# A change to a kernel

A Trainium2 kernel in Tile. Each change is traced through the code before it is run; then its result is given, and at the end why.

## The inputs

From the reference program:

~~~python
D_MODEL = 2048
BATCH = 1
SEQ = 256
DEPTH = 1
CHUNK = 64
EPS = 1e-6
A_WIDTH = D_MODEL
A_GROUPS = 8
A_GROUP_W = A_WIDTH // A_GROUPS
A_BLOCK = 128
B_HEAD_DIM = 128
B_HEADS = D_MODEL // B_HEAD_DIM
KV_LATENT = D_MODEL // 4
IDX_HEADS = D_MODEL // 128
IDX_DIM = 64
TOPK_MAX = 256
Q_BLOCK = 128
D_FF = ((8 * D_MODEL + 3 * 256 - 1) // (3 * 256)) * 256
SPLIT_SIZES = (2 * A_WIDTH, B_HEADS * B_HEAD_DIM, KV_LATENT, IDX_HEADS * IDX_DIM, IDX_DIM, IDX_HEADS, 2 * D_MODEL)
N_IN = 2 * A_WIDTH + B_HEADS * B_HEAD_DIM + KV_LATENT + IDX_HEADS * IDX_DIM + IDX_DIM + IDX_HEADS + 2 * D_MODEL
kernel_name = "hybrid_gmlp_dsa_block"
_first_inputs = setup_inputs
_narrow_inputs = setup_inputs
~~~

The reference program's inputs, by name, type and shape:

~~~text
x: float32 [1, 256, 2048]
norm1_g: float32 [1, 2048]
w_in: float32 [1, 2048, 11856]
a_ln_g: float32 [1, 2048]
a_ln_b: float32 [1, 2048]
a_w_s: float32 [1, 8, 128, 128]
a_b_s: float32 [1, 8, 128]
kv_norm_g: float32 [1, 512]
w_uk: float32 [1, 512, 16, 128]
w_uv: float32 [1, 512, 16, 128]
w_oa: float32 [1, 2048, 2048]
w_ob: float32 [1, 2048, 2048]
w_out: float32 [1, 2048, 2048]
norm2_g: float32 [1, 2048]
w_ff_gate: float32 [1, 2048, 5632]
w_ff_up: float32 [1, 2048, 5632]
w_ff_down: float32 [1, 5632, 2048]
final_g: float32 [2048]
~~~

## The kernel

This version passes the check below.

~~~python
from contextlib import ExitStack
import concourse.bass as bass
import concourse.tile as tile
from concourse import mybir
from concourse.masks import make_identity
from concourse._compat import with_exitstack
F32 = mybir.dt.float32
F32R = mybir.dt.float32r
BF16 = mybir.dt.bfloat16
I32 = mybir.dt.int32
AF = mybir.ActivationFunctionType
ALU = mybir.AluOpType
AX = mybir.AxisListType
P = 128
T = 256
D = 2048
KT = D // P
CHUNK = 64
EPS = 1e-6
HEADS = 16
LAT = 512
IDXH = 16
IDXD = 64
TOPK = 64
GROUPS = 8
FF = 5632
NFB = FF // 512
KVW = LAT + IDXD + IDXH
NEG = -1.0e38
MARK = -3.0e38
WARM = 8
@with_exitstack
def block_kernel(ctx: ExitStack, tc: tile.TileContext, a, out):
    nc = tc.nc
    const = ctx.enter_context(tc.tile_pool(name="const", bufs=1))
    wp = ctx.enter_context(tc.tile_pool(name="wp", bufs=4))
    tp = ctx.enter_context(tc.tile_pool(name="tp", bufs=24))
    np_ = ctx.enter_context(tc.tile_pool(name="np", bufs=11))
    sp = ctx.enter_context(tc.tile_pool(name="sp", bufs=1))
    acc_p = ctx.enter_context(tc.tile_pool(name="acc", bufs=4, space=bass.MemoryType.PSUM))
    aux_p = ctx.enter_context(tc.tile_pool(name="aux", bufs=4, space=bass.MemoryType.PSUM))
    def t_tile(name, dt=F32R):
        return tp.tile([P, 4, T], dt, tag="T", name=name)
    def n_tile(name):
        return np_.tile([P, 2, 512], F32, tag="N", name=name)
    def acc_tile(name):
        return acc_p.tile([P, 512], F32, tag="acc", name=name)
    def aux_tile(name):
        return aux_p.tile([P, 512], F32, tag="aux", name=name)
    def split(h, l, src, scale=None):
        hf = h.bitcast(F32)
        if scale is None:
            nc.scalar.activation(h, src, AF.Copy)
            nc.vector.tensor_tensor(l, src, hf, op=ALU.subtract)
        else:
            nc.scalar.activation(h, src, AF.Copy, scale=scale)
            nc.vector.scalar_tensor_tensor(l, src, scale, hf, op0=ALU.mult, op1=ALU.subtract)
    def wchunk(src, cols, keep=False):
        raw = wp.tile([P, 1024], F32, tag="raw", name="raw")
        if keep:
            h, l = (t_tile(z).rearrange("p a b -> p (a b)") for z in ("kept_h", "kept_l"))
        else:
            h = wp.tile([P, 1024], F32R, tag="wh", name="wh")
            l = wp.tile([P, 1024], F32R, tag="wl", name="wl")
        nc.sync.dma_start(raw[:, :cols], src)
        split(h[:, :cols], l[:, :cols], raw[:, :cols])
        return h, l
    def mm3(o, lh, ll, rh, rl, start, stop, **kw):
        nc.tensor.matmul(o, lh, rh, start=start, stop=False, **kw)
        nc.tensor.matmul(o, lh, rl, start=False, stop=False, **kw)
        nc.tensor.matmul(o, ll, rh, start=False, stop=stop, **kw)
    def nat_group(w, ks, x, name):
        acc = [acc_tile(f"{name}_{t}") for t in range(2)]
        for c in range(len(ks) // 2):
            wh, wl = wchunk(w[c], 1024)
            for j in range(2):
                i = 2 * c + j
                xh, xl = x(ks[i])
                for t in range(2):
                    s = slice(t * P, (t + 1) * P)
                    mm3(acc[t], xh[:, s], xl[:, s], wh[:, j * 512:(j + 1) * 512],
                        wl[:, j * 512:(j + 1) * 512], i == 0, i == len(ks) - 1)
        return acc
    def tr_group(w, ks, x, name, bank=acc_tile, beside=None):
        acc = [bank(f"{name}_{b}").rearrange("p (c t) -> p c t", c=2) for b in range(2)]
        for c in range(len(ks) // 2):
            wh, wl = wchunk(w[c], 1024)
            for j in range(2):
                i = 2 * c + j
                xh, xl = x(ks[i])
                for ct in range(4):
                    s = slice(j * 512 + ct * P, j * 512 + (ct + 1) * P)
                    o = acc[ct // 2][:, ct % 2, :]
                    last = i == len(ks) - 1
                    nc.tensor.matmul(o, wh[:, s], xh, start=(i == 0 and ct % 2 == 0), stop=False,
                                     skip_group_check=True)
                    nc.tensor.matmul(o, wh[:, s], xl, start=False, stop=False, skip_group_check=True)
                    nc.tensor.matmul(o, wl[:, s], xh, start=False, stop=last, skip_group_check=True)
            if beside is not None:
                beside(c)
        return acc
    def rsqrt(dst, src, mul, add, m, name):
        v = sp.tile([P, m], F32, tag=f"rs_v{m}", name=f"{name}_v", bufs=2)
        y = sp.tile([P, m], F32, tag=f"rs_y{m}", name=f"{name}_y", bufs=2)
        w = sp.tile([P, m], F32, tag=f"rs_w{m}", name=f"{name}_w", bufs=2)
        nc.vector.tensor_scalar(v, src, mul, add, op0=ALU.mult, op1=ALU.add)
        nc.vector.tensor_scalar(y.bitcast(I32), v.bitcast(I32), -0.5, 1597463007.0,
                                op0=ALU.mult, op1=ALU.add)
        for three in (3.0, 12.0, 768.0):
            if m == 1:
                nc.vector.scalar_tensor_tensor(w, y, y, v, op0=ALU.mult, op1=ALU.mult)
            else:
                nc.vector.tensor_tensor(w, y, y, op=ALU.mult)
                nc.vector.tensor_tensor(w, w, v, op=ALU.mult)
            nc.vector.scalar_tensor_tensor(y, w, three, y, op0=ALU.subtract, op1=ALU.mult)
        nc.vector.tensor_scalar(dst, y, -1.0 / 8192.0, None, op0=ALU.mult)
    def transposed(src, name, h, l, scale=None):
        for b in range(2):
            pt = aux_tile(f"{name}_pt{b}").rearrange("p (c t) -> p c t", c=2)
            for c in range(2):
                for t in range(2):
                    ct = 2 * b + c
                    nc.tensor.transpose(pt[:, c, t * P:(t + 1) * P], src[:, t, ct * P:(ct + 1) * P], ident)
            if scale is None:
                split(h[:, 2 * b:2 * b + 2], l[:, 2 * b:2 * b + 2], pt)
            else:
                for c in range(2):
                    ct = 2 * b + c
                    split(h[:, ct], l[:, ct], pt[:, c], scale=scale[:, ct:ct + 1])
    warm = const.tile([P, 512], BF16, name="warm")
    nc.vector.memset(warm, 0.0)
    table = const.tile([P, 1], BF16, name="table")
    nc.scalar.activation(table, warm[:, :1], AF.Copy)
    wps = aux_tile("warm_ps")
    for _ in range(WARM):
        nc.tensor.matmul(wps, warm[:, :P], warm, start=True, stop=True)
    xh_t = [t_tile(f"xh{i}") for i in range(4)]
    xl_t = [t_tile(f"xl{i}") for i in range(4)]
    xr_t = [n_tile(f"xr{i}").rearrange("p a b -> p (a b)").rearrange("p (k t) -> p k t", t=T) for i in range(4)]
    cols = const.tile([P, 44], F32, name="cols")
    g1, g2, gkv, bs = cols[:, 0:16], cols[:, 16:32], cols[:, 32:36], cols[:, 36:44]
    def x_load(k, n):
        nc.sync.dma_start(xr_t[k // 4][:, k % 4:k % 4 + n], a["xT"][:, k:k + n, :])
    def x_split(k):
        i, j = k // 4, k % 4
        split(xh_t[i][:, j], xl_t[i][:, j], xr_t[i][:, j], scale=g1[:, k:k + 1])
    def x_of(k):
        return xh_t[k // 4][:, k % 4], xl_t[k // 4][:, k % 4]
    ident = const.tile([P, P], F32, name="ident")
    make_identity(nc, ident)
    kd_h = sp.tile([P, 2, T], F32R, name="kd_h")
    kd_l = sp.tile([P, 2, T], F32R, name="kd_l")
    nc.gpsimd.memset(kd_h.bitcast(F32), 0.0)
    nc.gpsimd.memset(kd_l.bitcast(F32), 0.0)
    x_nat = a["x"].rearrange("(t p) (n c) -> n p t c", p=P, c=512)
    def sumsq(ss, src, n):
        for t in range(2):
            junk = sp.tile([P, 512], BF16, tag="junk", name="junk")
            nc.scalar.activation(junk, src[:, t], AF.Square, accum_out=ss[:, n, t:t + 1])
    def row_rstd(ss, name):
        s2 = sp.tile([P, 2], F32, name=f"{name}_s2")
        nc.vector.tensor_reduce(s2, ss.rearrange("p n t -> p t n"), axis=AX.X, op=ALU.add)
        r = const.tile([P, 2], F32, name=f"{name}_r")
        rsqrt(r, s2, 1.0 / D, EPS, 2, name)
        return r
    ss1 = sp.tile([P, 4, 2], F32, name="ss1")
    KS = list(range(KT))
    HW = KVW // 2
    kv = [[acc_tile(f"kv{b}{t}") for t in range(2)] for b in range(2)]
    for k in range(KT):
        wh, wl = wchunk(a["w_kv"][k], KVW)
        if k < 2 or k % 2 == 0:
            x_load(k, 1 if k < 2 else 2)
        if k == 0:
            nc.sync.dma_start(cols, a["cols"])
        x_split(k)
        xh, xl = x_of(k)
        for b in range(2):
            for t in range(2):
                s = slice(t * P, (t + 1) * P)
                mm3(kv[b][t][:, :HW], xh[:, s], xl[:, s], wh[:, b * HW:(b + 1) * HW],
                    wl[:, b * HW:(b + 1) * HW], k == 0, k == KT - 1)
    qi = []
    def index_queries(g, bank, beside=None):
        acc = tr_group(a["w_qi"][g], KS, x_of, f"qi{g}", bank, beside)
        h, l = t_tile(f"qih{g}"), t_tile(f"qil{g}")
        for b in range(2):
            split(h[:, 2 * b:2 * b + 2], l[:, 2 * b:2 * b + 2], acc[b])
        qi.append((h, l))
    def x_sums(c):
        if 0 < c < 5:
            xn = n_tile(f"xn{c}")
            nc.sync.dma_start(xn, x_nat[c - 1])
            sumsq(ss1, xn, c - 1)
    index_queries(0, aux_tile, x_sums)
    r1 = row_rstd(ss1, "r1")
    c_n = n_tile("c_n")
    kk = sp.tile([P, 2, 2, IDXD], F32, name="kk")
    wi = sp.tile([P, 2, IDXH], F32, name="wi")
    ssk = sp.tile([P, 2], F32, name="ssk")
    rk = sp.tile([P, 2], F32, name="rk")
    o1 = LAT - HW
    for t in range(2):
        r = r1[:, t:t + 1]
        nc.scalar.activation(c_n[:, t, :HW], kv[0][t][:, :HW], AF.Copy, scale=r)
        nc.scalar.activation(c_n[:, t, HW:], kv[1][t][:, :o1], AF.Copy, scale=r)
        for j in range(2):
            nc.vector.tensor_scalar(kk[:, t, j], kv[1][t][:, o1:o1 + IDXD], r, None, op0=ALU.mult)
        nc.vector.tensor_scalar(wi[:, t], kv[1][t][:, o1 + IDXD:HW], r, r, op0=ALU.mult, op1=ALU.mult)
        junk = sp.tile([P, 512], BF16, tag="junk", name="junk")
        nc.scalar.activation(junk, c_n[:, t], AF.Square, accum_out=ssk[:, t:t + 1])
    pk = aux_tile("pk")
    for t in range(2):
        nc.tensor.transpose(pk[:, t * P:(t + 1) * P], kk[:, t].rearrange("p a b -> p (a b)"), ident)
    for j in range(2):
        s = slice(64 * j, 64 * j + 64)
        split(kd_h[s, j], kd_l[s, j], pk[s, :T])
    rsqrt(rk, ssk, 1.0 / LAT, EPS, 2, "rk")
    for t in range(2):
        nc.vector.tensor_scalar(c_n[:, t], c_n[:, t], rk[:, t:t + 1], None, op0=ALU.mult)
    def c_of(k):
        return cT_h[:, k], cT_l[:, k]
    index_queries(1, acc_tile)
    cT_h, cT_l = t_tile("cT_h"), t_tile("cT_l")
    transposed(c_n, "cT", cT_h, cT_l, scale=gkv)
    score = [sp.tile([P, w], F32, name=f"score{i}") for i, w in enumerate((P, T))]
    def score_pair(hp):
        qh, ql = (z[:, hp % 4] for z in qi[hp // 4])
        for t in range(2):
            w = (t + 1) * P
            ps = aux_tile("lg").rearrange("p (a s) -> p a s", a=2)[:, :, :w]
            s = slice(t * P, (t + 1) * P)
            mm3(ps, qh[:, s], ql[:, s], kd_h[:, :, :w], kd_l[:, :, :w], True, True)
            rl = sp.tile([P, 2, T], F32, tag="z", name="rl", bufs=2)
            nc.scalar.activation(rl[:, :, :w], ps, AF.Relu, scale=(IDXD * IDXH) ** -0.5)
            for j in range(2):
                c = 2 * hp + j
                if c == 0:
                    nc.vector.tensor_scalar(score[t], rl[:, j, :w], wi[:, t, c:c + 1], None, op0=ALU.mult)
                else:
                    nc.vector.scalar_tensor_tensor(score[t], rl[:, j, :w], wi[:, t, c:c + 1], score[t],
                                                   op0=ALU.mult, op1=ALU.add)
    for hp in range(8):
        score_pair(hp)
    keep = sp.tile([P, T + P], F32, name="keep")
    for t in (1, 0):
        w = (t + 1) * P
        nc.vector.memset(score[t][0:CHUNK, w - CHUNK:w], NEG)
        for i in range(TOPK // 8):
            m8 = sp.tile([P, 8], F32, tag="m8", name="m8", bufs=2)
            nc.vector.max(m8, score[t])
            nc.vector.match_replace(score[t], m8, score[t], MARK)
        nc.vector.tensor_scalar(keep[:, :T] if t else keep[:, T:], score[t], 0.5 * (NEG + MARK), -1.0e30,
                                op0=ALU.is_gt, op1=ALU.mult)
    ascale = sp.tile([P, 2], F32, name="ascale")
    for t in range(2):
        nc.vector.tensor_scalar(ascale[:, 1 - t:2 - t], r1[:, t:t + 1], P ** -0.5, None, op0=ALU.mult)
    stats = sp.tile([P, 2, 4, 6], F32, name="stats")
    v_t, u_t = [], []
    def v_group(n):
        acc = nat_group(a["w_z"][4 + n], KS, x_of, f"v{n}")
        v = n_tile(f"v{n}")
        for t in range(2):
            nc.scalar.activation(v[:, t], acc[t], AF.Gelu_apprx_tanh, scale=r1[:, t:t + 1])
            nc.vector.bn_stats(stats[:, t, n], v[:, t])
        v_t.append(v)
    def u_group(n):
        acc = nat_group(a["w_z"][n], KS, x_of, f"u{n}")
        u = n_tile(f"u{n}")
        for t in range(2):
            nc.scalar.activation(u[:, t], acc[t], AF.Gelu_apprx_tanh, scale=r1[:, t:t + 1])
        u_t.append(u)
    for n in range(4):
        v_group(n)
    mv = sp.tile([P, 2, 2], F32, name="mv")
    rv = sp.tile([P, 2], F32, name="rv")
    for t in range(2):
        nc.vector.bn_aggr(mv[:, t], stats[:, t])
    rsqrt(rv, mv[:, :, 1], 1.0, EPS, 2, "rv")
    def layer_norm(n):
        gb = n_tile(f"gb{n}")
        nc.sync.dma_start(gb, a["ln"][n:n + 1].partition_broadcast(P))
        for t in range(2):
            nc.vector.tensor_scalar(v_t[n][:, t], v_t[n][:, t], mv[:, t, 0:1], rv[:, t:t + 1],
                                    op0=ALU.subtract, op1=ALU.mult)
        for j, op in ((0, ALU.mult), (1, ALU.add)):
            nc.vector.tensor_tensor(v_t[n], v_t[n], gb[:, j:j + 1].to_broadcast([P, 2, 512]), op=op)
    yb = []
    def attention(n):
        q = t_tile(f"q{n}", F32)
        acc = tr_group(a["w_q"][n], KS, x_of, f"q{n}")
        for b in range(2):
            nc.vector.tensor_copy(q[:, 2 * b:2 * b + 2], acc[b])
        k = t_tile(f"k{n}", F32)
        acc = tr_group(a["w_uk"][n], list(range(4)), c_of, f"k{n}")
        for b in range(2):
            nc.scalar.activation(k[:, 2 * b:2 * b + 2], acc[b], AF.Copy)
        v = t_tile(f"vv{n}", F32).rearrange("p a b -> p (a b)").rearrange("p (t c) -> p t c", t=2)
        acc = nat_group(a["w_uv"][n], list(range(4)), c_of, f"vv{n}")
        for t in range(2):
            nc.vector.tensor_copy(v[:, t], acc[t])
        yh, yl = t_tile(f"ybh{n}"), t_tile(f"ybl{n}")
        yb.append((yh, yl))
        po = None
        for i in range(4):
            ps = aux_tile("att")
            nc.tensor.matmul(ps[:, :T], q[:, i, P:], k[:, i], start=True, stop=True)
            nc.tensor.matmul(ps[:, T:T + P], q[:, i, :P], k[:, i, :P], start=True, stop=True)
            z = sp.tile([P, T + P], F32, tag="z", name="z", bufs=2)
            mx = sp.tile([P, 2], F32, tag="mx", name="mx", bufs=2)
            sm = sp.tile([P, 2], F32, tag="sm", name="sm", bufs=2)
            nc.vector.tensor_tensor(z, ps[:, :T + P], keep, op=ALU.add)
            parts = (slice(0, T), slice(T, T + P))
            for j, s in enumerate(parts):
                nc.vector.tensor_reduce(mx[:, j:j + 1], z[:, s], axis=AX.X, op=ALU.max)
            nc.vector.scalar_tensor_tensor(mx, mx, -1.0, ascale, op0=ALU.mult, op1=ALU.mult)
            for j, s in enumerate(parts):
                nc.scalar.activation(z[:, s], z[:, s], AF.Exp, scale=ascale[:, j:j + 1], bias=mx[:, j:j + 1],
                                     accum_out=sm[:, j:j + 1])
            nc.vector.reciprocal(sm, sm)
            for j, s in enumerate(parts):
                nc.vector.tensor_scalar(z[:, s], z[:, s], sm[:, j:j + 1], None, op0=ALU.mult)
            pt = aux_tile("pT")
            nc.tensor.transpose(pt[:, :P], z[:, T:], ident)
            nc.tensor.transpose(pt[:, P:T], z[:, :P], ident)
            nc.tensor.transpose(pt[:, T:T + P], z[:, P:T], ident)
            pts = sp.tile([P, T + P], F32, tag="pts", name="pts", bufs=2)
            nc.scalar.activation(pts, pt[:, :T + P], AF.Copy)
            if i % 2 == 0:
                po = aux_tile("po").rearrange("p (h t) -> p h t", h=2)
            hs = slice(i * P, (i + 1) * P)
            nc.tensor.matmul(po[:, i % 2], v[:, 0, hs], pts[:, :T], start=True, stop=False)
            nc.tensor.matmul(po[:, i % 2, P:], v[:, 1, hs], pts[:, T:], start=False, stop=True)
            if i % 2 == 1:
                split(yh[:, i - 1:i + 1], yl[:, i - 1:i + 1], po)
    for n in range(4):
        attention(n)
        u_group(n)
        layer_norm(n)
    ws = n_tile("ws").rearrange("p a b -> p (a b)").rearrange("p (g q) -> p g q", g=GROUPS)
    nc.vector.memset(ws[CHUNK:, :, :CHUNK], 0.0)
    nc.sync.dma_start(ws[:CHUNK], a["wsT"][:CHUNK])
    nc.sync.dma_start(ws[CHUNK:, :, CHUNK:], a["wsT"][CHUNK:, :, CHUNK:])
    ya = []
    for n in range(4):
        for j in range(2):
            g = 2 * n + j
            s = slice(256 * j, 256 * j + 256)
            ps = aux_tile("sv").rearrange("p (t c) -> p t c", t=2)
            nc.tensor.matmul(ps, ws[:, g], v_t[n][:, :, s], start=True, stop=True)
            nc.vector.scalar_tensor_tensor(u_t[n][:, :, s], ps, bs[:, g:g + 1], u_t[n][:, :, s],
                                           op0=ALU.add, op1=ALU.mult)
        h, l = t_tile(f"yah{n}"), t_tile(f"yal{n}")
        transposed(u_t[n], f"ya{n}", h, l)
        ya.append((h, l))
    def of(pairs):
        def f(k):
            h, l = pairs[k // 4]
            return h[:, k % 4], l[:, k % 4]
        return f
    def gate(g):
        acc = nat_group(a["w_g"][g], KS, x_of, f"g{g}")
        o = n_tile(f"gate{g}")
        for t in range(2):
            nc.scalar.activation(o[:, t], acc[t], AF.Sigmoid, scale=r1[:, t:t + 1])
        return o
    mix, mx_t = [], []
    for n in range(4):
        ga = gate(n)
        acc = nat_group(a["w_oa"][n], KS, of(ya), f"oa{n}")
        for t in range(2):
            nc.vector.tensor_tensor(ga[:, t], acc[t], ga[:, t], op=ALU.mult)
        mix.append(ga)
    for n in range(4):
        gb = gate(4 + n)
        acc = nat_group(a["w_ob"][n], KS, of(yb), f"ob{n}")
        for t in range(2):
            nc.vector.tensor_tensor(gb[:, t], acc[t], gb[:, t], op=ALU.mult)
            nc.vector.tensor_tensor(mix[n][:, t], mix[n][:, t], gb[:, t], op=ALU.add)
        h, l = t_tile(f"mxh{n}"), t_tile(f"mxl{n}")
        transposed(mix[n], f"mx{n}", h, l)
        mx_t.append((h, l))
    ss2 = sp.tile([P, 4, 2], F32, name="ss2")
    hn, hT = [], []
    for n in range(4):
        hx = n_tile(f"h{n}")
        nc.sync.dma_start(hx, x_nat[n])
        acc = nat_group(a["w_out"][n], KS, of(mx_t), f"out{n}")
        for t in range(2):
            nc.vector.tensor_tensor(hx[:, t], acc[t], hx[:, t], op=ALU.add)
        h, l = t_tile(f"hh{n}"), t_tile(f"hl{n}")
        transposed(hx, f"h{n}", h, l, scale=g2[:, 4 * n:4 * n + 4])
        sumsq(ss2, hx, n)
        hn.append(hx)
        hT.append((h, l))
    r2 = row_rstd(ss2, "r2")
    at = []
    def ff_block(b):
        acc = nat_group(a["w_fg"][b], KS, of(hT), f"fg{b}")
        s = n_tile(f"s{b}")
        for t in range(2):
            nc.scalar.activation(s[:, t], acc[t], AF.Silu, scale=r2[:, t:t + 1])
        acc = nat_group(a["w_fu"][b], KS, of(hT), f"fu{b}")
        for t in range(2):
            nc.vector.scalar_tensor_tensor(s[:, t], acc[t], r2[:, t:t + 1], s[:, t], op0=ALU.mult, op1=ALU.mult)
        h, l = t_tile(f"ah{b}"), t_tile(f"al{b}")
        transposed(s, f"a{b}", h, l)
        at.append((h, l))
    def down(b0, b1, n):
        acc = nat_group(a["w_fd"][n, 2 * b0:2 * b1], list(range(4 * b0, 4 * b1)), of(at), f"fd{n}")
        for t in range(2):
            nc.vector.tensor_tensor(hn[n][:, t], acc[t], hn[n][:, t], op=ALU.add)
    ends = (4, 8, NFB - 1)
    b0 = done = 0
    kept = []
    for e in ends:
        for b in range(done, e + 1):
            ff_block(b)
        done = e + 1
        for n in range(4):
            down(b0, e, n)
            if e == NFB - 1:
                kept.append([wchunk(a["w_fd"][n, 2 * e + c], 1024, keep=True) for c in range(2)])
        b0 = e
    fg = []
    for i in range(2):
        f = n_tile(f"fg{i}")
        nc.sync.dma_start(f, a["final_g"][i:i + 1].partition_broadcast(P))
        fg.append(f)
    o_nat = out.rearrange("(t p) (n c) -> t p n c", p=P, c=512)
    xh, xl = at[-1]
    def last(t, n, c0, w, ss):
        acc = acc_tile(f"last{n}")[:, :w]
        s = slice(t * P, (t + 1) * P)
        for k in range(4):
            wh, wl = (z[:, (k % 2) * 512 + c0:(k % 2) * 512 + c0 + w] for z in kept[n][k // 2])
            mm3(acc, xh[:, k, s], xl[:, k, s], wh, wl, k == 0, k == 3)
        h = hn[n][:, t, c0:c0 + w]
        nc.vector.tensor_tensor(h, acc, h, op=ALU.add)
        junk = sp.tile([P, 512], BF16, tag="junk", name="junk")
        nc.scalar.activation(junk[:, :w], h, AF.Square, accum_out=ss)
    for t in range(2):
        ss = sp.tile([P, 5], F32, tag="ss3", name="ss3", bufs=2)
        part = sp.tile([P, 1], F32, tag="part3", name="part3", bufs=2)
        r = sp.tile([P, 1], F32, tag="r3", name="r3", bufs=2)
        for n in range(3):
            last(t, n, 0, 512, ss[:, n:n + 1])
            nc.vector.tensor_tensor(hn[n][:, t], hn[n][:, t], fg[n // 2][:, n % 2], op=ALU.mult)
        last(t, 3, 0, 256, ss[:, 3:4])
        nc.vector.tensor_reduce(part, ss[:, :4], axis=AX.X, op=ALU.add)
        nc.vector.tensor_scalar(part, part, 1.0 / D, EPS, op0=ALU.mult, op1=ALU.add)
        last(t, 3, 256, 256, ss[:, 4:5])
        rsqrt(r, ss[:, 4:5], 1.0 / D, part, 1, "r3")
        for n in (2, 0, 3, 1):
            h = hn[n][:, t]
            if n < 2:
                nc.scalar.activation(h, h, AF.Copy, scale=r)
            elif n == 2:
                nc.vector.tensor_scalar(h, h, r, None, op0=ALU.mult)
            else:
                nc.vector.scalar_tensor_tensor(h, h, r, fg[1][:, 1], op0=ALU.mult, op1=ALU.mult)
            nc.sync.dma_start(o_nat[t, :, n], h)
def _layout(np, i):
    x = np.asarray(i["x"])[0]
    def chunks(w, width=512, per=2):
        k, n = w.shape
        w = w.reshape(k // (P * per), per, P, n // width, width)
        return np.ascontiguousarray(w.transpose(3, 0, 2, 1, 4)).reshape(n // width, k // (P * per), P, per * width)
    w_in = np.asarray(i["w_in"])[0]
    cuts = np.cumsum([2 * D, D, LAT, IDXH * IDXD, IDXD, IDXH])
    z, q, c, qi, ki, wi, g = np.split(w_in, cuts, axis=1)
    col = lambda v: np.asarray(v).reshape(-1, P).T
    ln = np.stack([np.asarray(i["a_ln_g"])[0].reshape(4, 512), np.asarray(i["a_ln_b"])[0].reshape(4, 512)], 1)
    return {
        "x": x,
        "xT": x.T.reshape(KT, P, T).transpose(1, 0, 2),
        "cols": np.concatenate([col(i["norm1_g"][0]), col(i["norm2_g"][0]), col(i["kv_norm_g"][0]),
                                np.asarray(i["a_b_s"])[0].T], axis=1),
        "ln": ln,
        "wsT": np.asarray(i["a_w_s"])[0].transpose(2, 0, 1),
        "w_kv": np.concatenate([c, ki, wi], axis=1).reshape(KT, P, KVW),
        "w_qi": chunks(qi),
        "w_q": chunks(q),
        "w_z": chunks(z),
        "w_g": chunks(g),
        "w_uk": chunks(np.asarray(i["w_uk"])[0].reshape(LAT, D)),
        "w_uv": chunks(np.asarray(i["w_uv"])[0].reshape(LAT, D)),
        "w_oa": chunks(np.asarray(i["w_oa"])[0]),
        "w_ob": chunks(np.asarray(i["w_ob"])[0]),
        "w_out": chunks(np.asarray(i["w_out"])[0]),
        "w_fg": chunks(np.asarray(i["w_ff_gate"])[0]),
        "w_fu": chunks(np.asarray(i["w_ff_up"])[0]),
        "w_fd": chunks(np.asarray(i["w_ff_down"])[0]),
        "final_g": np.asarray(i["final_g"]).reshape(2, 2, 512),
    }
def kernel(**inputs):
    import numpy as np
    import concourse.bacc as bacc
    from concourse.bass_utils import run_bass_kernel_spmd
    nc = bacc.Bacc("TRN2", target_bir_lowering=False, num_devices=1)
    arrays, a = {}, {}
    for name, v in _layout(np, inputs).items():
        v = np.ascontiguousarray(v)
        arrays[f"in_{name}"] = v
        a[name] = nc.dram_tensor(f"in_{name}", v.shape, mybir.dt.from_np(v.dtype), kind="ExternalInput").ap()
    out = nc.dram_tensor("out", (T, D), F32, kind="ExternalOutput").ap()
    with tile.TileContext(nc) as tc:
        block_kernel(tc, a, out)
    r = run_bass_kernel_spmd(nc, [arrays], core_ids=[0])
    return r.results[0]["out"].reshape(1, T, D)
~~~

## The check

Each version is built for the chip and then run in the instruction-level simulator with its race detector on. The run must end, and the outputs must be finite and agree with the reference within bounds. A version can fail by a data race, a semaphore race, a deadlock, NaN or inf, wrong values, a read of memory that it has not written, or a refusal by the build. The simulator fills memory that was never written with NaN and refuses most reads of bytes that still belong to an earlier tile. Tile gives a tile its slot at its first write; tiles of one tag take their slots in the order in which the code first writes them, while other ready work may be reordered; a deadlock over slots is found when the kernel is built. The race detector takes semaphore waits and drains, with what follows from them, as order. Queue order serves between TensorE's matmuls and transposes, except in the row-tile case below; on another engine it does not order a compute instruction's write after an earlier compute instruction's read, whatever the distance. It also counts as data races, when nothing orders them, two engines on one PSUM bank and 32-partition quadrant, reads included; two matmuls from different row tiles of one tiling mode into one bank and quadrant; and two Pool instructions in which different Q7 cores both read or both write the same 16 partitions, the cores being counted from each operand's start partition. A wait on an engine's compute instruction covers its earlier compute instructions. Most reads of SBUF or PSUM bytes last written under another tensor's name are refused, padding included.

## Change 1, to the kernel above

~~~diff
--- before.py
+++ after.py
@@ -69,6 +69,11 @@
         nc.tensor.matmul(o, lh, rh, start=start, stop=False, **kw)
         nc.tensor.matmul(o, lh, rl, start=False, stop=False, **kw)
         nc.tensor.matmul(o, ll, rh, start=False, stop=stop, **kw)
+    def mm3_beside(products, start, stop):
+        for i in range(3):
+            for o, lh, ll, rh, rl, first in products:
+                nc.tensor.matmul(o, (lh, lh, ll)[i], (rh, rl, rh)[i], start=start and first and i == 0,
+                                 stop=stop and i == 2, skip_group_check=True)
     def nat_group(w, ks, x, name):
         acc = [acc_tile(f"{name}_{t}") for t in range(2)]
         for c in range(len(ks) // 2):
@@ -76,10 +81,9 @@
             for j in range(2):
                 i = 2 * c + j
                 xh, xl = x(ks[i])
-                for t in range(2):
-                    s = slice(t * P, (t + 1) * P)
-                    mm3(acc[t], xh[:, s], xl[:, s], wh[:, j * 512:(j + 1) * 512],
-                        wl[:, j * 512:(j + 1) * 512], i == 0, i == len(ks) - 1)
+                cs = slice(j * 512, (j + 1) * 512)
+                mm3_beside([(acc[t], xh[:, s], xl[:, s], wh[:, cs], wl[:, cs], True)
+                            for t, s in enumerate((slice(0, P), slice(P, T)))], i == 0, i == len(ks) - 1)
         return acc
     def tr_group(w, ks, x, name, bank=acc_tile, beside=None):
         acc = [bank(f"{name}_{b}").rearrange("p (c t) -> p c t", c=2) for b in range(2)]
@@ -88,14 +92,10 @@
             for j in range(2):
                 i = 2 * c + j
                 xh, xl = x(ks[i])
-                for ct in range(4):
-                    s = slice(j * 512 + ct * P, j * 512 + (ct + 1) * P)
-                    o = acc[ct // 2][:, ct % 2, :]
-                    last = i == len(ks) - 1
-                    nc.tensor.matmul(o, wh[:, s], xh, start=(i == 0 and ct % 2 == 0), stop=False,
-                                     skip_group_check=True)
-                    nc.tensor.matmul(o, wh[:, s], xl, start=False, stop=False, skip_group_check=True)
-                    nc.tensor.matmul(o, wl[:, s], xh, start=False, stop=last, skip_group_check=True)
+                cut = [slice(j * 512 + ct * P, j * 512 + (ct + 1) * P) for ct in range(4)]
+                for c in range(2):
+                    mm3_beside([(acc[b][:, c], wh[:, cut[2 * b + c]], wl[:, cut[2 * b + c]], xh, xl, c == 0)
+                                for b in range(2)], i == 0, i == len(ks) - 1)
             if beside is not None:
                 beside(c)
         return acc
~~~

### Trace

1. The diff, in order.
 - Hunk 1 adds `mm3_beside(products, start, stop)`. It issues three rounds of matmuls over a list of (o, lh, ll, rh, rl, first), with `skip_group_check=True`.
 - Hunk 2 reworks `nat_group`: the two `acc[t]` banks (tag "acc") are now interleaved per round, with `cs` as the weight slice.
 - Hunk 3 reworks `tr_group`: four slices go in `cut`, then `for c in range(2)` issues two products per pass into `acc[0][:, c]` and `acc[1][:, c]`. The `beside(c)` call stays as context.
 - No pool, tag or semaphore line changes.

2. `mm3_beside`. For i = 0, 1, 2 the operands `(lh, lh, ll)[i], (rh, rl, rh)[i]` are lh·rh, lh·rl and ll·rh, the same three products as `mm3`. `start=start and first and i == 0` puts start only in the first round; `stop` falls in the third. The operands are the same F32R SBUF tiles and PSUM outputs as before, so they stay legal for TensorE.

3. `nat_group`, first trip: c=0, j=0, i=0. The order is acc[0] start, acc[1] start, then acc[0] and acc[1] twice more. Does the second start clear the first group's written bits? `acc = [acc_tile(f"{name}_{t}") for t in range(2)]` gives each a [128, 512] fp32 tile, 2 KiB per partition, so a whole bank. The Trainium skill's PSUM page says a first matmul clears the bits of one 2 KiB bank only, so the two groups are independent.
 - Middle trip, c=3, j=1: i=7, no start and no stop.
 - Last trip, c=7, j=1: i=15, stop set in round three.
 - No name here rebinds `c` or `j`; `mm3_beside`'s own `i` is local to it. This hunk keeps its values.

4. `tr_group`, start flags. At i=0 and inner c=0, `first` is `c == 0`, true for b=0 and b=1. Each bank gets one start, on its left 256 columns, and those columns finish their three rounds. Inner c=1 then writes columns 256 to 511 without start, where the bits were cleared by the bank-wide clear, so it overwrites and later accumulates. The start placement is sound for two regions sharing a bank.

5. `tr_group`, weight slices against outputs. The old output was `acc[ct // 2][:, ct % 2, :]` with slice ct. The new one is `acc[b][:, c]` with `cut[2 * b + c]`, so ct = 2b+c, b = ct//2, c = ct%2. The mapping agrees.

6. `tr_group`, loop variables. The outer loop is `for c in range(len(ks) // 2):` and the inner is `for c in range(2):`. Is the outer `c` used after the inner loop? Yes: `i = 2 * c + j` at j=1, and `beside(c)`. These are ordinary statements of one function, so they share one name. The comprehension inside binds only `b`.
 - Outer trip 0: `wchunk(w[0], 1024)`; j=0 gives i=0, x(ks[0]). The inner loop leaves c=1. j=1 gives i=2·1+1=3, x(ks[3]) instead of ks[1]. Then c=1, and `beside(1)`.
 - Outer trip 1: the iterator sets c=1; j=0 gives i=2, j=1 gives i=3, correct here. `beside(1)`.
 - Outer trip 4: j=0 gives i=8; j=1 gives i=3 instead of 9. `beside(1)` instead of `beside(4)`.
 - Outer trip 7: j=0 gives i=14; j=1 gives i=3 instead of 15. `beside(1)`.

7. Consequences for the products. The second half of every weight chunk except chunk 1's (K-tiles 1, 5, 7, 9, 11, 13, 15) is wrongly multiplied by x's K-tile 3. So the qi and q projections are wrong sums. For `w_uk` (four K-tiles) the sequence is 0, 3, 2, 3, so K-tile 1 is wrong too. That alone would be finite and wrong.

8. Stop flags. With KS, `i == len(ks) - 1` asks for 15, and i takes only even values and 3, so stop is never issued. Would that leave PSUM unreadable? The skill's PSUM page states that the last flag has no observable effect on trn2, and `skip_group_check=True` is set. How the builder treats an unclosed group with that flag is not shown; no failure is rested on it.

9. Consequences for `beside`. The call is `index_queries(0, aux_tile, x_sums)`, and `x_sums(c)` acts on `0 < c < 5`. It now runs eight times, always with c=1: `nc.sync.dma_start(xn, x_nat[0])`, then `sumsq(ss1, xn, 0)`. This writes `ss1[:, 0, 0:1]` and `ss1[:, 0, 1:2]`, eight times over. In the old code c=1..4 wrote n=0..3.

10. Who else writes `ss1[:, 1:4]`? `ss1 = sp.tile([P, 4, 2], F32, name="ss1")` is only allocated; no memset exists, and `sumsq(ss1, ...)` appears only in `x_sums`. Then `r1 = row_rstd(ss1, "r1")` runs `nc.vector.tensor_reduce(s2, ss1.rearrange("p n t -> p t n"), axis=AX.X, op=ALU.add)`, reading all eight floats per partition. Six of the eight were never written.
 - Could the bytes hold something finite from an earlier tile? The pool has bufs=1 and no other printed tile bears the name ss1; even if they did, that read would be refused as another tensor's bytes.
 - Otherwise they hold NaN.

11. Does anything stop earlier? Eight "N" tiles named xn1 instead of four: the pool has 11 slots, four held by xr until their splits, and each xn is freed by its two Square activations. They can rotate, so no slot cycle. `nc.sync.dma_start(xn, ...)` targets are whole, matching tiles. Repeated writes to `ss1[:, 0]` all come from ScalarE under Tile's tracking. Nothing here raises a race or a deadlock.

12. Weighing. Two faults share one cause, the rebinding of `c`. The wrong K-tiles corrupt qi first, but they stay finite and are seen only at the output comparison. The reduction over `ss1` is certain on every schedule and touches unwritten bytes during the run. The forecast is a failure by reading never-written memory at `row_rstd(ss1, "r1")`, with NaN as the nearest alternative label.

Verdict before the run: it reads memory that it has not written, or goes out of bounds (chance of passing: 1 in 100).

### Result

The version read memory that it had not written, or went out of bounds.

~~~text
RuntimeError: Attempt to read data for sbuf tensor ss1_111 (id: 24) accessed memory that's partially uninitialized
~~~

## Trying a fix

Steps 6, 9 and 10 found this fault. The message names `ss1_111`, the tile `ss1`, as partially uninitialized: `x_sums` fills only `ss1[:, 0]`, because `for c in range(2):` in `tr_group` rebinds the chunk counter. The repair has to give the inner loop its own name, which also mends `i`.

~~~diff
--- before.py
+++ after.py
@@ -94,6 +94,6 @@
                 xh, xl = x(ks[i])
                 cut = [slice(j * 512 + ct * P, j * 512 + (ct + 1) * P) for ct in range(4)]
-                for c in range(2):
-                    mm3_beside([(acc[b][:, c], wh[:, cut[2 * b + c]], wl[:, cut[2 * b + c]], xh, xl, c == 0)
+                for half in range(2):
+                    mm3_beside([(acc[b][:, half], wh[:, cut[2 * b + half]], wl[:, cut[2 * b + half]], xh, xl, half == 0)
                                 for b in range(2)], i == 0, i == len(ks) - 1)
             if beside is not None:
~~~

With `half` as the inner name, `c` keeps the chunk number, so `i` runs 0 to 15, the stop flag falls at 15 and `beside(c)` fills all four slices of `ss1`. Each bank still gets one start, on its left half, before its right half is written. No tile or slot count changes. The remaining risk is the interleaved groups, which use separate banks and skip the group check; the sums keep their order per output, so a pass is likely. Chance of passing: 95 in 100.

The patched version passed the check.

The run confirms that the renamed inner loop cures the fault: `c` stays the chunk number, so the change keeps its interleaving in both `nat_group` and `tr_group`, and no order is added. The outputs agreed with the reference, so the corrected `i` is covered too. The patch gives nothing up and needs no other place mended. That no tile count changes holds against the kernel before change 1; against the failing version, the patch takes the `xn` tiles from eight back to four. The patched version was not run on a chip.

## Why change 1 failed

The deciding rule is Python's scoping, read from the code: nested `for` statements of one function that name the same loop variable bind one name, and the outer iterator resets it only at its next trip. A comprehension's variable is its own. Before the change, `tr_group` looped over `ct` inside the chunk loop, so nothing rebound `c` before `beside(c)`. A chip would be harmed: stale SBUF bytes would enter `r1`, and the projections would be wrong sums (not run).

The trace in hindsight. The forecast was right, and by the real cause. Step 6 decided it, and steps 9 and 10 carried it to `ss1`; the recount agrees with all three.

Step 8 left open how the builder treats a group without stop under `skip_group_check=True`; the result shows that the run got as far as reading `ss1`, so the build did not refuse it. The wrong K-tiles were never compared with the reference, as the run ended earlier; the patched version lacks that fault.

To carry over. When a change adds a nested Python loop inside an existing one, check whether its variable is already bound by the outer loop, and follow every later use in that body, callbacks such as `beside(c)` included, to the operands that it selects and the buffers whose coverage depends on it.
